# A change to a kernel

A Trainium2 kernel in Tile. Each change is traced through the code before it is run; then its result is given, and at the end why.

## The inputs

From the reference program:

~~~python
D_MODEL = 1024
BATCH = 1
SEQ = 256
DEPTH = 2
N_META = 16
BLOCK = 128
WINDOW = 128
RET_HEADS = 8
RET_QK_DIM = D_MODEL // 16
RET_V_DIM = D_MODEL // 8
ATT_Q_HEADS = 8
ATT_KV_HEADS = 2
ATT_GROUP = ATT_Q_HEADS // ATT_KV_HEADS
ATT_HEAD_DIM = D_MODEL // 16
ROPE_DIM = ATT_HEAD_DIM // 4
ROPE_THETA = 500000.0
XPOS_THETA = 10000.0
D_FF = 4 * D_MODEL
EPS = 1e-6
NEG_INF = -1e30
RET_QK = RET_HEADS * RET_QK_DIM
RET_V = RET_HEADS * RET_V_DIM
ATT_Q = ATT_Q_HEADS * ATT_HEAD_DIM
ATT_KV = ATT_KV_HEADS * ATT_HEAD_DIM
SPLITS = (RET_QK, RET_QK, RET_V, RET_V, ATT_Q, ATT_KV, ATT_KV, D_MODEL, D_MODEL)
D_IN = sum(SPLITS)
kernel_name = "hybrid_retention_swa_gated_encoder"
_drawn_inputs = setup_inputs
def setup_inputs(seed: int = 0) -> dict:
    key = jax.random.key(seed)
    ks = jax.random.split(key, 14)
    f = jnp.float32
    nrm = lambda k, shape, s: jax.random.normal(k, shape, f) * s
    heads = np.arange(RET_HEADS)
    base = np.log(-np.log(1.0 - 2.0 ** (-5.0 - heads))).astype(np.float32)
    return {
        "x": nrm(ks[0], (BATCH, SEQ, D_MODEL), 1.0),
        "meta_tokens": nrm(ks[1], (N_META, D_MODEL), 1.0),
        "w_in": nrm(ks[2], (DEPTH, D_MODEL, D_IN), D_MODEL ** -0.5),
        "w_ret_o": nrm(ks[3], (DEPTH, RET_V, D_MODEL), RET_V ** -0.5),
        "w_att_o": nrm(ks[4], (DEPTH, ATT_Q, D_MODEL), ATT_Q ** -0.5),
        "w_mix_o": nrm(ks[5], (DEPTH, D_MODEL, D_MODEL), D_MODEL ** -0.5),
        "w_ff1": nrm(ks[6], (DEPTH, D_MODEL, D_FF), D_MODEL ** -0.5),
        "w_ff2": nrm(ks[7], (DEPTH, D_FF, D_MODEL), D_FF ** -0.5),
        "norm_mix_pre": 1.0 + nrm(ks[8], (DEPTH, D_MODEL), 0.02),
        "norm_mix_post": 1.0 + nrm(ks[9], (DEPTH, D_MODEL), 0.02),
        "norm_ff_pre": 1.0 + nrm(ks[10], (DEPTH, D_MODEL), 0.02),
        "norm_ff_post": 1.0 + nrm(ks[11], (DEPTH, D_MODEL), 0.02),
        "ret_decay": jnp.asarray(base)[None, None, :] + nrm(ks[12], (DEPTH, 2, RET_HEADS), 0.05),
        "attn_sink": nrm(ks[13], (DEPTH, ATT_Q_HEADS), 0.5),
    }
def setup_inputs(seed=0):
    import zlib
    import numpy as np
    out = dict(_drawn_inputs(seed))
    spreads = {}
    factors = {'norm_ff_pre': 2.819, 'norm_ff_post': 3.083, 'attn_sink': 8.0, 'norm_mix_post': 2.899}
    for name, (base, spread) in spreads.items():
        noise = np.random.default_rng([zlib.crc32(name.encode()), seed]).standard_normal(out[name].shape)
        drawn = base * np.exp(spread * noise) if base else spread * noise
        out[name] = __import__('jax').numpy.asarray(drawn.astype(out[name].dtype))
    for name, factor in factors.items():
        out[name] = (out[name] * factor).astype(out[name].dtype)
    return out
~~~

## The kernel

This version passes the check below.

~~~python
from contextlib import ExitStack
import numpy as np
import concourse.bass as bass
import concourse.tile as tile
from concourse import mybir
from concourse._compat import with_exitstack
F32 = mybir.dt.float32
F32R = mybir.dt.float32r
F16 = mybir.dt.float16
BF16 = mybir.dt.bfloat16
AF = mybir.ActivationFunctionType
ALU = mybir.AluOpType
PSUM = bass.MemoryType.PSUM
P = 128
D = 1024
KD = D // P
SEQ = 256
NM = 16
T = SEQ + NM
DEPTH = 2
WIN = 128
FF = 4 * D
KF = FF // P
UNITS = 46 + 4 + 8 + 8 + 32 + 32
TW = 400
LAG = 4
F = [8, 9, 6, 6, 2, 7, 2, 5, 4]
BEHIND = 4
SUM = 8
LAG0 = 4
WARM = 10
MATS = ["eye", "cen", "o1024", "o128", "blk"]
@with_exitstack
def encoder(ctx: ExitStack, tc: tile.TileContext, order, w, h_in, gains, dec, decm, sink, sinkm, tabs, mats, esel, masks, rel, relm, grow, out):
    nc = tc.nc
    V, A, PE = nc.vector, nc.scalar, nc.tensor
    mul, add, sub, mn = ALU.mult, ALU.add, ALU.subtract, ALU.min
    def pool(name, bufs=1, **kw):
        return ctx.enter_context(tc.tile_pool(name=name, bufs=bufs, **kw))
    const = pool("const")
    big = pool("big")
    ring = pool("ring", 4)
    one = pool("one")
    two = pool("two", 2)
    four = pool("four", 4)
    psum = pool("psum", space=PSUM)
    BANKS = {"a": 3, "s": 2, "t": 2, "o": 1}
    turn = [0]
    def slot(i, name, shape=(KD, T), dt=F32):
        return big.tile([P] + list(shape), dt, tag=f"b{i}", name=name)
    def rows(t):
        return [t[:, k] for k in range(t.shape[1])]
    def half(i, name, dt=F32):
        return rows(slot(i, name, (4, T), dt))
    def bank(tag, shape=None):
        t = psum.tile([P, 512], F32, tag=tag, name="ps_" + tag, bufs=BANKS[tag])
        if shape is None:
            return t
        n = int(np.prod(shape))
        v = t[:, :n]
        if len(shape) == 2:
            v = v.rearrange("p (a b) -> p a b", a=shape[0])
        elif len(shape) == 3:
            v = v.rearrange("p (a b c) -> p a b c", a=shape[0], b=shape[1])
        return v
    def wide():
        turn[0] += 1
        return "asatats"[turn[0] % 7]
    def f(t):
        return t.bitcast(F32)
    def stt(o, a, s, b, op0=mul, op1=mul):
        V.scalar_tensor_tensor(out=o, in0=a, scalar=s, in1=b, op0=op0, op1=op1)
    def split(xh, xl, x):
        A.activation(xh, x, AF.Copy)
        V.tensor_tensor(out=xl, in0=x, in1=f(xh), op=sub)
    def load(ap, dt=F32, name=None):
        t = const.tile(list(ap.shape), dt, name=name)
        nc.sync.dma_start(t, ap)
        return t
    count = {"load": 0}
    raws = []
    held = {}
    rounded = []
    def fetch(parts=1):
        i = count["load"]
        count["load"] += 1
        raw = ring.tile([P, D], F32, tag="raw", name="raw", bufs=3)
        n = D // parts
        cuts = [slice(j * n, (j + 1) * n) for j in range(parts)]
        raws.append((raw, cuts))
        for c in cuts:
            nc.sync.dma_start(raw[:, c], w[i][:, c])
            yield
    def unit(*name):
        i = len(order)
        order.append(name)
        if not raws:
            list(fetch())
        raw, cuts = raws.pop(0)
        wh = ring.tile([P, D], F32R, tag="wh", name="wh")
        wl = ring.tile([P, D], F32R, tag="wl", name="wl")
        for c in cuts:
            if i in held:
                with tc.issue_after(held[i]):
                    A.activation(wh[:, c], raw[:, c], AF.Copy)
            else:
                rounded.append(A.activation(wh[:, c], raw[:, c], AF.Copy).ins)
            V.tensor_tensor(out=wl[:, c], in0=raw[:, c], in1=f(wh[:, c]), op=sub)
        return wh, wl
    def mm3(ps, ah, al, bh, bl, first=True, last=True):
        PE.matmul(ps, ah, bh, start=first, stop=False)
        PE.matmul(ps, ah, bl, start=False, stop=False)
        return PE.matmul(ps, al, bh, start=False, stop=last)
    deferred = []
    def flush():
        while deferred:
            deferred.pop(0)()
    def product(x, c0, tag, *name):
        wh, wl = unit(*name)
        ps = bank(tag, [T])
        for k in range(KD):
            sl = slice(k * P, (k + 1) * P)
            ins = mm3(ps[:, c0:], wh[:, sl], wl[:, sl], x[0][:, k, c0:], x[1][:, k, c0:], k == 0, k == KD - 1)
            if k == LAG and deferred:
                with tc.issue_after(ins.ins):
                    flush()
            yield ins, ps
    def proj(x, c0, tag, *name):
        for _, ps in product(x, c0, tag, *name):
            pass
        return ps
    def newton(y1, x, e, y, w2):
        sq = A.activation(w2, y, AF.Square)
        if e:
            stt(w2, x, e, w2, op0=add)
        else:
            V.tensor_tensor(out=w2, in0=x, in1=w2, op=mul)
        if y1 is not None:
            stt(y1, w2, 3.0, y, op0=sub)
        return sq
    idle = const.tile([P, P], F32, name="idle")
    V.memset(idle, 0.0)
    def warm(n):
        ps = bank("t", [P])
        for _ in range(n):
            tc.keep_in_program_order(PE.matmul(ps, idle, idle, start=True, stop=True))
    def mean(parts, c0):
        ms = bank("o", [T])
        for i, p in enumerate(parts):
            PE.matmul(ms[:, c0:], mat["o1024"], p[:, c0:], start=i == 0, stop=i == len(parts) - 1)
        return ms
    def rsqrt(y1, ms, c0):
        y = two.tile([P, T], F32, tag="t1", name="y")
        w2 = two.tile([P, T], F32, tag="t2", name="w2")
        A.activation(y[:, c0:], ms[:, c0:], AF.Ln)
        A.activation(y[:, c0:], y[:, c0:], AF.Exp, scale=-0.5)
        return y, w2, newton(None if y1 is None else y1[:, c0:], ms[:, c0:], 0.0, y[:, c0:], w2[:, c0:])
    warm(WARM)
    h = const.tile([P, KD, T], F32, name="h")
    g = const.tile([P, DEPTH, 4, KD], F32, name="g")
    heads = [slot(5 + i, "leads", (2, D)) for i in range(2)]
    leads = [heads[j // 2][:, j % 2] for j in range(4)]
    def lead_in(queue, j, c):
        c = slice(512 * c, 512 * c + 512)
        queue.dma_start(leads[j][:, c], w[j][:, c])
    lead_in(nc.scalar, 0, 0)
    nc.sync.dma_start(g, gains)
    nc.sync.dma_start(h[:, 0], h_in[:, 0])
    lead_in(nc.scalar, 0, 1)
    A.preload_act_table_set("natural_log_exp_and_others")
    nc.sync.dma_start(h[:, 1], h_in[:, 1])
    for j in range(1, 4):
        lead_in(nc.sync, j, 0)
        nc.sync.dma_start(h[:, 2 * j:2 * j + 2], h_in[:, 2 * j:2 * j + 2])
        lead_in(nc.sync, j, 1)
    count["load"] = 4
    for _ in range(3):
        list(fetch())
    eps = const.tile([P, 1], F32, name="eps")
    V.memset(eps, 1e-6)
    def square(src, c0):
        sq = two.tile([P, T], F32, tag="sq", name="sq", bufs=3)
        A.activation(sq[:, c0:], src, AF.Square)
        return sq
    def enter(l, n, c0, update):
        x = slot(0, "uh", dt=F32R), slot(1, "ul", dt=F32R)
        ss = one.tile([P, T], F32, tag="ss", name="ss")
        lag = KD if n else LAG0
        def accumulate(k):
            sq = square(h[:, k, c0:], c0)
            if k == 0:
                V.tensor_scalar(out=ss[:, c0:], in0=sq[:, c0:], scalar1=8e-6, scalar2=None, op0=add)
            else:
                V.tensor_tensor(out=ss[:, c0:], in0=ss[:, c0:], in1=sq[:, c0:], op=add)
        for k in range(KD):
            if update:
                update(k)
            gk = g[:, l, n, k:k + 1]
            A.activation(x[0][:, k, c0:], h[:, k, c0:], AF.Copy, scale=gk)
            stt(x[1][:, k, c0:], h[:, k, c0:], gk, f(x[0][:, k, c0:]), op1=sub)
            if k >= lag:
                accumulate(k - lag)
        if update and n == 0:
            for k in range(KD - lag, KD):
                accumulate(k)
        return x, ss, accumulate
    def lead():
        x = slot(0, "uh", dt=F32R), slot(1, "ul", dt=F32R)
        s8 = slot(7, "s8")
        ss = one.tile([P, T], F32, tag="ss", name="ss")
        ps = [bank("asas"[m], [T]) for m in range(4)]
        behind = {}
        def put(e, method, *args, **kw):
            if e in behind:
                with tc.issue_after(behind[e]):
                    ins = method(*args, **kw)
            else:
                ins = method(*args, **kw)
            behind[e] = ins.ins
        def squares(j):
            put("A", A.activation, s8[:, 2 * j:2 * j + 2], h[:, 2 * j:2 * j + 2], AF.Square)
        def add_squares(j):
            put("V", V.scalar_tensor_tensor, out=s8[:, 0:2], in0=s8[:, 0:2], scalar=4e-6 if j == 1 else 0.0, in1=s8[:, 2 * j:2 * j + 2], op0=add, op1=add)
        for k in range(KD):
            j, c = k // 2, slice(k % 2 * 512, k % 2 * 512 + 512)
            if k % 2 == 0:
                order.append(("lead", j))
                wh = ring.tile([P, D], F32R, tag="wh", name="wh")
                wl = ring.tile([P, D], F32R, tag="wl", name="wl")
            gk = g[:, 0, 0, k:k + 1]
            put("A", A.activation, wh[:, c], leads[j][:, c], AF.Copy)
            put("A", A.activation, x[0][:, k], h[:, k], AF.Copy, scale=gk)
            put("V", V.scalar_tensor_tensor, out=x[1][:, k], in0=h[:, k], scalar=gk, in1=f(x[0][:, k]), op0=mul, op1=sub)
            put("V", V.tensor_tensor, out=wl[:, c], in0=leads[j][:, c], in1=f(wh[:, c]), op=sub)
            if k in (3, 5, 7):
                squares((k - 3) // 2)
            if k in (6, 7):
                add_squares(k - 5)
            for m in range(4):
                o = k % 2 * 512 + m * P
                mm3(ps[m], wh[:, o:o + P], wl[:, o:o + P], x[0][:, k], x[1][:, k], k == 0, k == KD - 1)
        squares(3)
        add_squares(3)
        put("V", V.tensor_tensor, out=ss, in0=s8[:, 0], in1=s8[:, 1], op=add)
        return x, ss, ps
    def leave(l, n, c0, products, init=None):
        yg = slot(4, "yg")
        ss = one.tile([P, T], F32, tag="ss", name="ss2")
        for m, ps in products:
            sq = square(ps[:, c0:], c0)
            A.activation(yg[:, m, c0:], ps[:, c0:], AF.Copy, scale=g[:, l, n, m:m + 1])
            if m == 0 and init is None:
                V.tensor_scalar(out=ss[:, c0:], in0=sq[:, c0:], scalar1=8e-6, scalar2=None, op0=add)
            elif m < KD - 1:
                V.tensor_tensor(out=ss[:, c0:], in0=(init if m == 0 else ss)[:, c0:], in1=sq[:, c0:], op=add)
        y1 = one.tile([P, T], F32, tag="rb", name="y1")
        ms = mean([ss, sq], c0)
        warm(10)
        y, w2, sq = rsqrt(None, ms, c0)
        held[len(order) + 3] = sq.ins
        def update(k):
            yk = yg[:, k, c0:]
            if k == 0:
                V.tensor_tensor(out=yk, in0=yk, in1=y[:, c0:], op=mul)
                stt(yk, w2[:, c0:], 3.0, yk, op0=sub)
                stt(h[:, k, c0:], yk, -0.5, h[:, k, c0:], op1=add)
                stt(y1[:, c0:], w2[:, c0:], 3.0, y[:, c0:], op0=sub)
            else:
                stt(yk, yk, -0.5, y1[:, c0:])
                V.tensor_tensor(out=h[:, k, c0:], in0=h[:, k, c0:], in1=yk, op=add)
        return update
    mat = {}
    def zeros(shape, name, dt=F32):
        t = const.tile(shape, dt, name=name)
        nc.gpsimd.memset(f(t) if dt == F32R else t, 0.0)
        return t
    kblk = [zeros([P, 4, 4, 32], f"kblk{i}", F32R) for i in range(3)]
    vblk = zeros([P, 4, 32], "vblk")
    kal = zeros([P, 2, T], "kal", F32R)
    ql1 = zeros([P, 4, T], "ql1", F32R)
    lows, odds = slice(64, 128), (slice(32, 64), slice(96, 128))
    def fourfold(x):
        return x.unsqueeze(1).to_broadcast([x.shape[0], 4, 16])
    def late_constants():
        es_sb = load(esel, name="esel")
        mask = load(masks, BF16, name="mask")
        rel_sb = load(rel, F16, name="rel")
        relm_sb = load(relm, F16, name="relm")
        sk = load(sink, name="sk")
        skm = load(sinkm, name="skm")
        de = load(dec, name="de")
        dem = load(decm, name="dem")
        A.activation(de, de, AF.Exp)
        A.activation(dem, dem, AF.Exp)
        for x in (de, dem):
            V.tensor_scalar(out=x, in0=x, scalar1=-1.0, scalar2=None, op0=mul)
        skn = const.tile(list(sk.shape), F32, name="skn")
        skmn = const.tile(list(skm.shape), F32, name="skmn")
        V.tensor_scalar(out=skn, in0=sk, scalar1=-1.0, scalar2=None, op0=mul)
        V.tensor_scalar(out=skmn, in0=skm, scalar1=-1.0, scalar2=None, op0=mul)
        return es_sb, mask, rel_sb, relm_sb, skn, skmn, de, dem
    XOR16 = [i ^ 16 for i in range(32)]
    XOR8 = [i ^ 8 for i in range(32)]
    for l in range(DEPTH):
        c0 = 16 * l
        if l == 0:
            u, ss, early = lead()
        else:
            u, ss, _ = enter(l, 0, 0, update)
            early = [proj(u, 0, "asas"[i], "v_r", i) for i in range(4)]
        if l == 0:
            mat_sb = load(mats, name="mats")
            mat.update((n, mat_sb[:, i]) for i, n in enumerate(MATS))
        tab = one.tile([P, 4, T], F32, tag="tab", name="tab")
        nc.sync.dma_start(tab, tabs)
        rb = one.tile([P, T], F32, tag="rb", name="rb")
        *_, sq = rsqrt(rb, mean([ss], 0), 0)
        if l == 0:
            held[len(order) + 2] = sq.ins
        early.append(proj(u, 0, "a", "v_r", 4))
        def rotated(ps, base, perm, cc):
            sl = slice(cc, T)
            t1 = two.tile([P, T], F32, tag="t1", name="t1")
            t2 = two.tile([P, T], F32, tag="t2", name="t2")
            V.tensor_tensor(out=t1[:, sl], in0=ps[:, sl], in1=tab[:, base + 1, sl], op=mul)
            V.stream_shuffle(t2[:, sl], t1[:, sl], perm)
            V.tensor_tensor(out=t1[:, sl], in0=ps[:, sl], in1=tab[:, base, sl], op=mul)
            V.tensor_tensor(out=t2[:, sl], in0=t1[:, sl], in1=t2[:, sl], op=add)
            return t2
        pads = slot("10a", "pads", (896,))
        vtm = pads[:, 0:512].rearrange("p (a c k) -> p a c k", a=4, c=4)
        va_pad = [pads[:, 512:704], pads[:, 704:896]]
        V.memset(pads, 0.0)
        vr = slot(2, "vr", (2, D))
        vm = one.tile([P, 8, P], F32R, tag="vm", name="vm")
        if l == 0:
            cst = late_constants()
            m0 = slot(7, "m0", (2176,))
            qblk, pm, pmblk, pmt, ka0 = (m0[:, a:b] for a, b in ((0, 512), (512, 784), (784, 1296), (1296, 1552), (1552, 1824)))
            V.memset(qblk, 0.0)
        es_sb, mask, rel_sb, relm_sb, skn, skmn, de, dem = cst
        ka = [one.tile([P, T], F32R, tag=f"ka{i}", name="ka") for i in range(2)]
        halves = slice(0, 64), slice(64, 128)
        qa = slot(8, "qa", (2, 4, T), F32R)
        vat = one.tile([P, T], F32, tag="vat", name="vat")
        tpv = {}
        def value_r(hh):
            q, m = hh // 4, hh % 4
            if m == 0:
                tpv[q] = bank("s", [4, P]), [bank("t") for _ in range(2)]
            tpm, tps = tpv[q]
            vt = two.tile([P, T], F32, tag="t1", name="vt")
            stt(vt, early.pop(0) if early else proj(u, 0, "a", "v_r", hh), -0.5, rb)
            mine = vtm[:, m]
            V.tensor_copy(mine[:, :, 16 * (m % 2):16 * (m % 2) + 16], fourfold(vt[:, 0:16]))
            def centre():
                PE.matmul(tpm[:, m], mine, mat["cen"], start=True, stop=True)
                for c in range(2):
                    PE.matmul(tps[c][:, m * P:(m + 1) * P], vt[:, 16 + c * P:16 + (c + 1) * P], mat["cen"], start=True, stop=True)
                if m == 3:
                    for c in range(2):
                        A.activation(vr[:, c, q * 512:(q + 1) * 512], tps[c], AF.Copy)
                    A.activation(vm[:, 4 * q:4 * q + 4], tpm, AF.Copy)
                    for r in odds:
                        low = vm[r, 4 * q:4 * q + 4]
                        V.tensor_tensor(out=low, in0=tpm[r], in1=f(low), op=sub)
            deferred.append(centre)
            if early:
                flush()
        def key_a():
            r = rotated(proj(u, 0, "a", "k_a", 0), 2, XOR8, 0)
            for a in range(2):
                for b in range(2):
                    A.activation(ka[a][halves[b]], r[halves[a]], AF.Copy)
            for a in range(2):
                V.tensor_tensor(out=kal[halves[a], a], in0=r[halves[a]], in1=f(ka[a][halves[a]]), op=sub)
            if l == 0:
                V.tensor_copy(ka0, r)
        def query_a(t):
            r = rotated(proj(u, c0, "a", "q_a", t), 2, XOR8, c0)
            for a in range(2):
                hi, lo = halves[a], halves[1 - a]
                A.activation(qa[hi, a, t, c0:], r[hi, c0:], AF.Copy, scale=-0.125)
                stt(qa[lo, a, t, c0:], r[hi, c0:], -0.125, f(qa[hi, a, t, c0:]), op1=sub)
            if l == 0:
                for gg in range(2):
                    rows = slice(64 * gg, 64 * gg + 64)
                    o = P * t + 32 * t + 16 * gg
                    V.tensor_scalar(out=qblk[rows, o:o + 16], in0=r[rows, 0:16], scalar1=-0.125, scalar2=None, op0=mul)
        for hh in range(5):
            value_r(hh)
            if hh in (2, 3):
                stt(tab[:, hh], tab[:, hh], -0.5, rb)
        key_a()
        for i in range(3):
            value_r(5 + i)
            query_a(i)
        stt(vat, proj(u, 0, "a", "v_a", 0), -0.5, rb)
        query_a(3)
        for i in range(2):
            stt(tab[:, i], tab[:, i], -0.5, rb)
        vmp = one.tile([P, P], F32R, tag="vmp", name="vmp")
        for gg in range(2):
            V.tensor_copy(vblk[64 * gg:64 * gg + 64, :, 16 * gg:16 * gg + 16], fourfold(vat[64 * gg:64 * gg + 64, 0:16]))
        tp = bank("t")
        for c in range(2):
            PE.transpose(tp[:, c * P:(c + 1) * P], vat[:, 16 + c * P:16 + (c + 1) * P], mat["eye"])
        PE.transpose(tp[:, 256:384], vblk, mat["eye"])
        for c in range(2):
            V.tensor_copy(va_pad[c].rearrange("p (a b) -> p a b", a=3)[:, 0::2], tp[:, c * P:(c + 1) * P].rearrange("p (a b) -> p a b", a=2))
        V.tensor_copy(vmp, tp[:, 256:384])
        for r in odds:
            V.tensor_tensor(out=vmp[r], in0=tp[r, 256:384], in1=f(vmp[r]), op=sub)
        qk = [slot(3 + i, "qk", (2, 4, T), F32R) if i == 0 else slot(9, "qkl", (2, 4, T), F32R) for i in range(2)]
        ao = slot(5, "ao", (2, 4, T), F32R)
        ql = slot("10b", "ql", (4, T), F32R), ql1
        nc.gpsimd.memset(f(ql[0][halves[1]]), 0.0)
        gt = slot(4, "gt")
        thr = slot(6, "thr")
        gate = {"g_r": rows(gt), "gate_r": rows(thr)}
        queue = []
        for t in range(4):
            queue += [("q_r", t), ("g_r", 2 * t), ("k_r", t), ("g_r", 2 * t + 1)]
        queue += [(n, m) for n in ("gate_r", "gate_a") for m in range(KD)]
        current = []
        anchor = [None]
        def finish(name, i, ps):
            if name in gate:
                if i == len(gate[name]):
                    gate[name] += half("10b", "tha")
                stt(gate[name][i][:, c0:], ps[:, c0:], -0.5, rb[:, c0:])
            else:
                j, cc = (0, c0) if name == "q_r" else (1, 0)
                r = rotated(ps, 0, XOR16, cc)
                for a in range(2):
                    hi, lo = halves[a], halves[1 - a]
                    x = qk[j][hi, a, i, cc:]
                    A.activation(x, r[hi, cc:], AF.Copy)
                    if j:
                        V.tensor_tensor(out=qk[1][lo, a, i, cc:], in0=r[hi, cc:], in1=f(x), op=sub)
                        V.tensor_copy(kblk[a][:, i, :, 16 * a:16 * a + 16], fourfold(f(qk[1][:, a, i, 0:16])))
                        V.tensor_copy(kblk[2][hi, i, :, 16 * a:16 * a + 16], fourfold(f(x[:, 0:16])))
                    else:
                        A.activation(qk[0][lo, a, i, cc:], r[hi, cc:], AF.Copy)
                        V.tensor_tensor(out=ql[a][hi, i, cc:], in0=r[hi, cc:], in1=f(x), op=sub)
        def fill(n):
            for _ in range(n):
                if not current:
                    if not queue:
                        return
                    name, i = queue.pop(0)
                    cc = 0 if name == "k_r" else c0
                    current.append((name, i, product(u, cc, "a", name, i), [0]))
                name, i, gen, done = current[0]
                ins, ps = next(gen)
                anchor[0] = ins.ins
                done[0] += 1
                if done[0] == KD:
                    list(gen)
                    current.pop()
                    finish(name, i, ps)
        def behind():
            return tc.issue_after(anchor[0])
        def softmax(ps, mk, sn, rs):
            m1 = four.tile([P, 1], F32, tag="m1", name="m1")
            sm = four.tile([P, 1], F32, tag="sm", name="sm")
            ex = two.tile([P, T + 1], F32, tag="tt", name="ex")
            A.activation(ps[:, T:T + 1], sn, AF.Copy)
            V.tensor_tensor_reduce(out=ps[:, :T], in0=ps[:, :T], in1=mk, scale=1.0, scalar=sn, op0=add, op1=mn, accum_out=m1)
            A.activation(ex, ps[:, :T + 1], AF.Exp, scale=-1.0, bias=m1, accum_out=sm)
            V.reciprocal(rs, sm)
            return ex
        if l == 0:
            ps = bank("s")
            for t in range(4):
                PE.matmul(ps[:, :T], qblk[:, t * P:(t + 1) * P], ka0, start=t == 0, stop=t == 3)
            rs = four.tile([P, 1], F32, tag="rs", name="rs")
            ex = softmax(ps, mask[:, 2], skmn[:, l:l + 1], rs)
            V.tensor_scalar(out=pm, in0=ex[:, :T], scalar1=rs, scalar2=None, op0=mul)
            for c in range(4):
                V.tensor_tensor(
                    out=pmblk.rearrange("p (t c g k) -> p t c g k", t=4, c=4, g=2)[:, :, c],
                    in0=mat["blk"].rearrange("p (t g k) -> p t g k", t=4, g=2),
                    in1=pm[:, 0:16].unsqueeze(1).unsqueeze(1).to_broadcast([P, 4, 2, 16]),
                    op=mul,
                )
            tp = bank("t", [2, P])
            for c in range(2):
                PE.transpose(tp[:, c], pm[:, 16 + c * P:16 + (c + 1) * P], mat["eye"])
            V.tensor_copy(pmt.rearrange("p (a b) -> p a b", a=2), tp)
        pmk, pns, pts = {}, {}, {}
        def score(hh):
            t, gg = hh // 2, hh % 2
            if gg == 0:
                pmk[t] = two.tile([P, 2, 4, 32], F32, tag="pmk", name="pmk")
            pns[hh] = []
            for it in range(2):
                ps = bank("s")
                sl = slice(16 + it * P, 16 + (it + 1) * P)
                PE.matmul(ps[:, :T], qa[:, gg, t, sl], ka[gg], start=True, stop=False)
                PE.matmul(ps[:, :T], qa[:, gg, t, sl], kal[:, gg], start=False, stop=True)
                rs = four.tile([P, 1], F32, tag="rs", name="rs")
                ex = softmax(ps, mask[:, it], skn[:, l, hh:hh + 1], rs)
                V.tensor_scalar(out=pmk[t][:, it, :, 16 * gg:16 * gg + 16], in0=fourfold(ex[:, 0:16]), scalar1=rs, scalar2=None, op0=mul)
                pn = four.tile([P, SEQ], F32, tag="sd", name="pn")
                A.activation(pn, ex[:, 16:T], AF.Copy, scale=rs)
                pns[hh].append(pn)
        def turned(hh):
            tp = bank("t", [2, 2, P])
            for it in range(2):
                for c in range(2):
                    PE.transpose(tp[:, c, it], pns[hh][it][:, c * P:(c + 1) * P], mat["eye"])
            pt = four.tile([P, 2, T], F32, tag="pt", name="pt", bufs=3)
            A.activation(pt[:, :, 16:].rearrange("p c (i q) -> p c i q", i=2), tp, AF.Copy)
            if l == 0:
                V.tensor_copy(pt[:, :, 0:16], pmt.rearrange("p (a b) -> p a b", a=2)[:, :, 16 * hh:16 * hh + 16])
            pts[hh] = pt
            if hh % 2:
                t = hh // 2
                tp = bank("t", [T])
                for it in range(2):
                    PE.transpose(tp[:, 16 + it * P:16 + (it + 1) * P], pmk[t][:, it], mat["eye"])
                if l == 0:
                    PE.matmul(tp[:, 0:16], pmblk[:, P * t:P * t + P], es_sb, start=True, stop=True)
                ptm = two.tile([P, T], F32R, tag="tb", name="ptm")
                A.activation(ptm[:, c0:], tp[:, c0:], AF.Copy)
                V.tensor_tensor(out=ptm[lows, c0:], in0=tp[lows, c0:], in1=f(ptm[lows, c0:]), op=sub)
                pmk[t] = ptm
        def attended(t):
            po = bank("o", [T])
            for gg in range(2):
                for c in range(2):
                    PE.matmul(po[:, c0:], va_pad[c][:, 64 * gg:64 * gg + P], pts[2 * t + gg][:, c, c0:], start=gg == 0 and c == 0, stop=False)
            PE.matmul(po[:, c0:], vmp, pmk[t][:, c0:], start=False, stop=True)
            A.activation(ao[:, 0, t, c0:], po[:, c0:], AF.Copy)
            V.tensor_tensor(out=ao[:, 1, t, c0:], in0=po[:, c0:], in1=f(ao[:, 0, t, c0:]), op=sub)
        if l:
            fill(F[8])
            with behind():
                score(0)
        else:
            score(0)
        fill(F[0])
        for hh in range(8):
            with behind():
                if hh < 7:
                    score(hh + 1)
                turned(hh)
            fill(F[1])
            if hh % 2:
                with behind():
                    attended(hh // 2)
            fill(F[2])
        while current or len(queue) > 16:
            fill(1)
        tg = slot(8, "tg")
        A.activation(tg[:, :, c0:], gt[:, :, c0:], AF.Tanh, scale=0.5)
        tc.keep_in_program_order(A.preload_act_table_set("natural_log_exp_and_others"))
        tha = gate["gate_a"] = half("10a", "tha")
        tm = one.tile([P, 4, T], F32R, tag="tab", name="tm")
        def meta(t):
            x = two.tile([P, T], F32, tag="t1", name="tmx")
            A.activation(x[:, c0:], relm_sb[:, 0, c0:], AF.Exp, scale=dem[:, l, 0, t:t + 1])
            if c0 == 0:
                tb = two.tile([P, P], F32, tag="tb", name="tb")
                A.activation(tb[:, :16], relm_sb[:, 1, :16], AF.Exp, scale=dem[:, l, 1, t:t + 1])
                V.tensor_tensor(out=x[:, :16], in0=x[:, :16], in1=tb[:, :16], op=mul)
            ps = bank("s", [T])
            for i, q in enumerate((qk[0][:, 0, t], qk[0][:, 1, t], ql[0][:, t], ql[1][:, t])):
                PE.matmul(ps[:, c0:], kblk[min(i, 2)][:, t], q[:, c0:], start=i == 0, stop=i == 3)
            stt(x[:, c0:], ps[:, c0:], 0.125, x[:, c0:])
            A.activation(tm[:, t, c0:], x[:, c0:], AF.Copy)
            V.tensor_tensor(out=tm[lows, t, c0:], in0=x[lows, c0:], in1=f(tm[lows, t, c0:]), op=sub)
        sds, pos, pvs = {}, {}, {}
        def similar(hh):
            gg, t = hh % 2, hh // 2
            tt = two.tile([P, TW], F32, tag="tt", name="tt")
            tb = two.tile([P, P], F32, tag="tb", name="tb")
            A.activation(tt[:, 144:], rel_sb[:, 0, 144:], AF.Exp, scale=de[:, l, 0, hh:hh + 1])
            A.activation(tt[:, :144], rel_sb[:, 1, :144], AF.Exp, scale=de[:, l, 1, hh:hh + 1])
            A.activation(tb, rel_sb[:, 1, 144:144 + P], AF.Exp, scale=de[:, l, 1, hh:hh + 1])
            V.tensor_tensor(out=tt[:, 144:144 + P], in0=tt[:, 144:144 + P], in1=tb, op=mul)
            sds[hh] = []
            for c in range(2):
                ps = bank("s")
                sl = slice(16 + c * P, 16 + (c + 1) * P)
                PE.matmul(ps[:, c0:T], qk[1][:, gg, t, sl], qk[0][:, gg, t, c0:], start=True, stop=False)
                PE.matmul(ps[:, c0:T], qk[1][:, gg, t, sl], ql[gg][:, t, c0:], start=False, stop=True)
                sd = four.tile([P, T], F32, tag="sd", name="sd")
                o = c0 + P - P * c
                stt(sd[:, c0:], ps[:, c0:T], 0.125, tt[:, o:o + T - c0])
                sds[hh].append(sd)
        def retained(hh):
            t = hh // 2
            po = pos[hh] = bank("ot"[hh % 2], [T])
            for c in range(2):
                PE.matmul(po[:, c0:], vr[:, c, hh * P:(hh + 1) * P], sds[hh][c][:, c0:], start=c == 0, stop=False)
            PE.matmul(po[:, c0:], vm[:, hh], tm[:, t, c0:], start=False, stop=True)
            pvs[hh] = square(po[:, c0:], c0)
        def normed(hh):
            pv = bank("t", [T])
            PE.matmul(pv[:, c0:], mat["o128"], pvs[hh][:, c0:], start=True, stop=True)
            y = two.tile([P, T], F32, tag="t1", name="vy")
            w2 = two.tile([P, T], F32, tag="t2", name="vw")
            A.activation(y[:, c0:], pv[:, c0:], AF.Ln, bias=eps)
            last = A.activation(y[:, c0:], y[:, c0:], AF.Exp, scale=-0.5)
            newton(w2[:, c0:], pv[:, c0:], 1e-6, y[:, c0:], w2[:, c0:])
            stt(w2[:, c0:], w2[:, c0:], -0.25, gt[:, hh, c0:])
            V.tensor_tensor(out=w2[:, c0:], in0=pos[hh][:, c0:], in1=w2[:, c0:], op=mul)
            split(rh[:, hh, c0:], rl[:, hh, c0:], w2[:, c0:])
            return last
        similar(0)
        fill(F[3])
        with behind():
            meta(0)
        fill(F[4])
        for hh in range(8):
            with behind():
                if hh < 7:
                    similar(hh + 1)
                retained(hh)
            fill(F[7])
            if hh == 0:
                for m in range(KD):
                    stt(gt[:, m, c0:], tg[:, m, c0:], 1.0, gt[:, m, c0:], op0=add)
                rh, rl = slot(7, "rh", dt=F32R), slot(8, "rl", dt=F32R)
            if hh % 2 and hh < 7:
                with behind():
                    meta((hh + 1) // 2)
            fill(F[6])
            with behind():
                last = normed(hh)
            fill(F[5])
        while queue or current:
            fill(1)
        with tc.issue_after(last.ins):
            A.activation(thr[:, :, c0:], thr[:, :, c0:], AF.Tanh, scale=0.5)
            for x in tha:
                A.activation(x[:, c0:], x[:, c0:], AF.Tanh, scale=0.5)
        tc.keep_in_program_order(A.preload_act_table_set("natural_log_exp_and_others"))
        for m2 in range(4):
            wh, wl = unit("att_o", m2)
            for i in range(2):
                m = 2 * m2 + i
                ps = bank(wide(), [T])
                for k in range(4):
                    sl = slice((4 * i + k) * P, (4 * i + k + 1) * P)
                    mm3(ps[:, c0:], wh[:, sl], wl[:, sl], ao[:, 0, k, c0:], ao[:, 1, k, c0:], k == 0, k == 3)
                stt(tha[m][:, c0:], tha[m][:, c0:], 1.0, ps[:, c0:], op0=add)
        z = slot(2, "zh", dt=F32R), slot(3, "zl", dt=F32R)
        for m in range(KD):
            ps = proj((rh, rl), c0, wide(), "ret_o", m)
            stt(thr[:, m, c0:], thr[:, m, c0:], 1.0, ps[:, c0:], op0=add)
            V.tensor_tensor(out=tha[m][:, c0:], in0=tha[m][:, c0:], in1=thr[:, m, c0:], op=add)
            A.activation(z[0][:, m, c0:], tha[m][:, c0:], AF.Copy, scale=0.5)
            stt(z[1][:, m, c0:], tha[m][:, c0:], 0.5, f(z[0][:, m, c0:]), op1=sub)
        def mixed():
            pair = [product(z, c0, wide(), "mix", m) for m in range(2)]
            for p in pair:
                for _ in range(KD - 1):
                    next(p)
            for m in range(KD):
                *_, (_, ps) = pair[m] if m < 2 else product(z, c0, wide(), "mix", m)
                yield m, ps
        update = leave(l, 1, c0, mixed())
        u, ss, accumulate = enter(l, 2, c0, update)
        fs, behind = [], []
        def squared(ps, fh, fl):
            t1 = two.tile([P, T], F32, tag="t1", name="ft")
            t2 = two.tile([P, T], F32, tag="t2", name="ft2")
            A.activation(t1[:, c0:], ps[:, c0:], AF.Relu)
            A.activation(t2[:, c0:], t1[:, c0:], AF.Square)
            split(fh, fl, t2[:, c0:])
        for m in range(KF):
            if m % KD == 0:
                a, b = ((5, 7), (8, 9), (6, 10), (2, 3))[m // KD]
                fs.append((rows(slot(a, "fh", dt=F32R)), half("10a", "fl", F32R) + half("10b", "fl", F32R) if b == 10 else rows(slot(b, "fl", dt=F32R))))
            ps = proj(u, c0, wide(), "ff1", m)
            if l == 0 and 0 <= m - SUM < KD:
                accumulate(m - SUM)
            if l == 0 and m == SUM + KD:
                e2 = one.tile([P, T], F32, tag="rb", name="e2")
                A.activation(e2, mean([ss], c0), AF.Square, scale=8e-6 ** 0.5)
            behind.append((ps, fs[-1][0][m % KD][:, c0:], fs[-1][1][m % KD][:, c0:]))
            if len(behind) > BEHIND:
                squared(*behind.pop(0))
        while behind:
            squared(*behind.pop(0))
        if l == 0:
            def ff2():
                for m in range(KD):
                    ps = bank(wide(), [T])
                    for q in range(4):
                        wh, wl = unit("ff2", m, q)
                        for k in range(KD):
                            sl = slice(k * P, (k + 1) * P)
                            mm3(ps[:, c0:], wh[:, sl], wl[:, sl], fs[q][0][k][:, c0:], fs[q][1][k][:, c0:], q == 0 and k == 0, q == 3 and k == KD - 1)
                    yield m, ps
            update = leave(l, 3, c0, ff2(), e2)
    ht = slot(4, "ht", (2, D))
    for i in range(2):
        for j in range(2):
            tp = bank(wide(), [4, P])
            for k in range(4):
                PE.transpose(tp[:, k], h[:, 4 * j + k, NM + i * P:NM + (i + 1) * P], mat["eye"])
            A.activation(ht[:, i, j * 512:(j + 1) * 512].rearrange("p (a b) -> p a b", a=4), tp, AF.Copy)
    yt = slot(0, "yt", (2, D))
    gj = slot(1, "gj", (2, D))
    gr, junk = gj[:, 0], gj[:, 1]
    nc.sync.dma_start(gr, grow)
    hs = const.tile([P, 2], F32, name="hs")
    for i in range(2):
        A.activation(junk, ht[:, i], AF.Square, accum_out=hs[:, i:i + 1])
    V.tensor_scalar(out=hs, in0=hs, scalar1=1.0 / D, scalar2=1e-6, op0=mul, op1=add)
    ex2 = const.tile([P, 2], F32, name="ex2")
    stt(ex2, hs, 1e-6, hs)
    ysum = const.tile([P, 2, 2], F32, name="ysum")
    yr = const.tile([P, 2], F32, name="yr")
    def scaled(i):
        x = four.tile([P, 1], F32, tag="x", name="x")
        y = four.tile([P, 1], F32, tag="y", name="y")
        e, s = ex2[:, i:i + 1], ysum[:, i, 1:2]
        A.activation(y, s, AF.Ln, bias=e, scale=1.0 / D)
        A.activation(y, y, AF.Exp, scale=-0.5)
        stt(x, s, 1.0 / D, e, op1=add)
        V.tensor_scalar(out=x, in0=x, scalar1=y, scalar2=y, op0=mul, op1=mul)
        stt(yr[:, i:i + 1], x, 3.0, y, op0=sub)
    for j in range(2):
        pss = [bank(wide()) for _ in range(2)]
        def half(i, uu, wh, wl):
            for k in range(2):
                kk = 2 * uu + k
                sl = slice(k * 512, (k + 1) * 512)
                tk = slice(NM + i * P, NM + (i + 1) * P)
                xh, xl = (fs[kk // KD][b][kk % KD][:, tk] for b in range(2))
                PE.matmul(pss[i], xh, wh[:, sl], start=kk == 0, stop=False)
                PE.matmul(pss[i], xh, wl[:, sl], start=False, stop=False)
                PE.matmul(pss[i], xl, wh[:, sl], start=False, stop=kk == KF - 1)
        late = []
        for uu in range(KF // 2):
            wu = unit("ff2t", j, uu)
            half(0, uu, *wu)
            if j == 1 and uu >= KF // 2 - 3:
                late.append((uu, wu))
            else:
                half(1, uu, *wu)
        for uu, wu in late:
            half(1, uu, *wu)
        for i in range(2):
            sl = slice(j * 512, (j + 1) * 512)
            A.activation(junk[:, :512], pss[i], AF.Square, accum_out=ysum[:, i, j:j + 1])
            if j == 0:
                stt(ex2[:, i:i + 1], ysum[:, i, 0:1], 1.0 / D, ex2[:, i:i + 1], op1=add)
            else:
                scaled(i)
            stt(yt[:, i, sl], pss[i], -0.5, gr[:, sl])
    for i in range(2):
        for a, b in ((0, 512), (512, 768), (768, 1024)) if i else ((0, 512), (512, 1024)):
            sl = slice(a, b)
            stt(yt[:, i, sl], yt[:, i, sl], yr[:, i:i + 1], ht[:, i, sl], op1=add)
            (nc.scalar if i and a == 512 else nc.sync).dma_start(out[i * P:(i + 1) * P, sl], yt[:, i, sl])
def _shape_constants():
    f4 = np.float32
    pos = np.arange(T).astype(f4)
    def cs(theta, rot):
        fr = np.power(f4(theta), -np.arange(0, rot, 2, dtype=f4) / f4(rot)).astype(f4)
        ang = (pos[:, None] * fr[None, :]).astype(f4)
        return np.cos(ang).astype(f4).T, np.sin(ang).astype(f4).T
    tabs = np.zeros((P, 4, T), f4)
    c, s = cs(10000.0, 64)
    for hb in range(2):
        for half in range(2):
            b = 64 * hb + 32 * half
            fr = slice(16 * half, 16 * half + 16)
            tabs[b:b + 16, 0] = c[fr]
            tabs[b + 16:b + 32, 0] = c[fr]
            tabs[b:b + 16, 1] = s[fr]
            tabs[b + 16:b + 32, 1] = -s[fr]
    c, s = cs(500000.0, 16)
    tabs[:, 2] = 1.0
    for hb in range(2):
        b = 64 * hb
        tabs[b:b + 8, 2] = c
        tabs[b + 8:b + 16, 2] = c
        tabs[b:b + 8, 3] = s
        tabs[b + 8:b + 16, 3] = -s
    eye = np.eye(P, dtype=f4)
    mats = np.stack([
        eye,
        eye - f4(1.0 / P),
        np.full((P, P), 1.0 / D, f4),
        np.full((P, P), 1.0 / P, f4),
        np.kron(np.eye(8, dtype=f4), np.ones((16, 16), f4)),
    ], axis=1)
    esel = np.tile(np.eye(16, dtype=f4), (8, 1))
    key = np.arange(T)
    masks = np.zeros((P, 3, T), f4)
    qpos = np.stack([NM + np.arange(P), NM + P + np.arange(P), np.tile(np.arange(16), 8)], 1)
    ok = (key[None, None, :] < NM) | (np.abs(qpos[:, :, None] - key[None, None, :]) <= WIN)
    masks[~ok] = 1e30
    masks = masks.astype(mybir.dt.np(BF16))
    r = np.arange(TW)[None, :] - 144 - np.arange(P)[:, None]
    rel = np.stack([np.maximum(r, 0), np.maximum(-r, 0)], 1).astype(np.float16)
    r = np.arange(T)[None, :] - np.tile(np.arange(16), 8)[:, None]
    relm = np.stack([np.maximum(r, 0), np.maximum(-r, 0)], 1).astype(np.float16)
    return dict(tabs=tabs, mats=mats, esel=esel, masks=masks, rel=rel, relm=relm)
def _weights(order, w_in, w_ret_o, w_att_o, w_mix_o, w_ff1, w_ff2):
    perm = np.concatenate([np.arange(0, 16), np.arange(32, 48), np.arange(16, 32), np.arange(48, 64)])
    rp = (64 * np.arange(8)[:, None] + perm[None, :]).reshape(-1)
    heads = np.stack([np.arange(4), np.arange(4) + 4], 1).reshape(-1)
    ap = (64 * heads[:, None] + np.arange(64)[None, :]).reshape(-1)
    def tiles(a):
        kk, n = a.shape
        return a.reshape(kk // P, P, n // P, P).transpose(2, 1, 0, 3).reshape(-1, P, kk)
    layers = []
    for l in range(DEPTH):
        names = ["q_r", "k_r", "v_r", "g_r", "q_a", "k_a", "v_a", "gate_r", "gate_a"]
        src = dict(zip(names, np.split(w_in[l], np.cumsum([512, 512, 1024, 1024, 512, 128, 128, 1024]), axis=1)))
        src["q_r"], src["k_r"], src["q_a"] = src["q_r"][:, rp], src["k_r"][:, rp], src["q_a"][:, ap]
        src |= {"ret_o": w_ret_o[l], "mix": w_mix_o[l], "ff1": w_ff1[l]}
        src = {n: tiles(x) for n, x in src.items()}
        src["lead"] = src["v_r"][:4].reshape(4, P, 4, 2, P).transpose(2, 1, 3, 0, 4).reshape(4, P, D)
        src["att_o"] = tiles(w_att_o[l][ap]).reshape(4, 2, P, 512).transpose(0, 2, 1, 3).reshape(4, P, D)
        src["ff2"] = tiles(w_ff2[l]).reshape(8, P, 4, D).transpose(0, 2, 1, 3)
        src["ff2t"] = w_ff2[l].reshape(16, 2, P, 2, 512).transpose(3, 0, 2, 1, 4).reshape(2, 16, P, D)
        layers.append(src)
    return np.stack([layers[i // UNITS][name][tuple(at)] for i, (name, *at) in enumerate(order)])
def kernel(**inputs):
    import concourse.bacc as _bacc
    from concourse.bass_utils import run_bass_kernel_spmd as _run
    a = {k: np.asarray(v) for k, v in inputs.items()}
    hcat = np.concatenate([a["meta_tokens"], a["x"][0]], axis=0)
    gains = np.stack([a["norm_mix_pre"], a["norm_mix_post"], a["norm_ff_pre"], a["norm_ff_post"]], 1)
    heads = np.stack([np.arange(4), np.arange(4) + 4], 1).reshape(-1)
    sink = a["attn_sink"][:, heads]
    dec = a["ret_decay"]
    arrays = {
        "h_in": hcat.reshape(T, KD, P).transpose(2, 1, 0),
        "gains": gains.reshape(DEPTH, 4, KD, P).transpose(3, 0, 1, 2),
        "dec": np.broadcast_to(dec[None], (P, DEPTH, 2, 8)),
        "decm": np.tile(np.repeat(dec.reshape(DEPTH, 2, 4, 2).transpose(3, 0, 1, 2), 16, axis=0), (4, 1, 1, 1)),
        "sink": np.broadcast_to(sink[None], (P, DEPTH, 8)),
        "sinkm": np.repeat(sink.T, 16, axis=0),
    }
    arrays |= _shape_constants()
    arrays["grow"] = np.broadcast_to(a["norm_ff_post"][DEPTH - 1][None], (P, D))
    nc = _bacc.Bacc("TRN2", target_bir_lowering=False, num_devices=1)
    args = [nc.dram_tensor("in_w", (DEPTH * UNITS, P, D), F32, kind="ExternalInput").ap()]
    feed = {}
    for n, x in arrays.items():
        x = feed[f"in_{n}"] = np.ascontiguousarray(x)
        args.append(nc.dram_tensor(f"in_{n}", x.shape, mybir.dt.from_np(x.dtype), kind="ExternalInput").ap())
    args.append(nc.dram_tensor("out_0", (SEQ, D), F32, kind="ExternalOutput").ap())
    order = []
    with tile.TileContext(nc) as tc:
        encoder(tc, order, *args)
    feed["in_w"] = _weights(order, a["w_in"], a["w_ret_o"], a["w_att_o"], a["w_mix_o"], a["w_ff1"], a["w_ff2"])
    r = _run(nc, [feed], core_ids=[0])
    return r.results[0]["out_0"].reshape(1, SEQ, D)
~~~

## The check

Each version is built for the chip and then run in the instruction-level simulator with its race detector on. The run must end, and the outputs must be finite and agree with the reference within bounds. A version can fail by a data race, a semaphore race, a deadlock, NaN or inf, wrong values, a read of memory that it has not written, or a refusal by the build. The simulator fills memory that was never written with NaN and refuses most reads of bytes that still belong to an earlier tile. Tile gives a tile its slot at its first write; tiles of one tag take their slots in the order in which the code first writes them, while other ready work may be reordered; a deadlock over slots is found when the kernel is built.

## Change 1, to the kernel above

~~~diff
--- before.py
+++ after.py
@@ -33,7 +33,7 @@
 @with_exitstack
 def encoder(ctx: ExitStack, tc: tile.TileContext, order, w, h_in, gains, dec, decm, sink, sinkm, tabs, mats, esel, masks, rel, relm, grow, out):
     nc = tc.nc
-    V, A, PE = nc.vector, nc.scalar, nc.tensor
+    V, A, PE, G = nc.vector, nc.scalar, nc.tensor, nc.gpsimd
     mul, add, sub, mn = ALU.mult, ALU.add, ALU.subtract, ALU.min
     def pool(name, bufs=1, **kw):
         return ctx.enter_context(tc.tile_pool(name=name, bufs=bufs, **kw))
@@ -80,7 +80,6 @@
     count = {"load": 0}
     raws = []
     held = {}
-    rounded = []
     def fetch(parts=1):
         i = count["load"]
         count["load"] += 1
@@ -100,12 +99,11 @@
         wh = ring.tile([P, D], F32R, tag="wh", name="wh")
         wl = ring.tile([P, D], F32R, tag="wl", name="wl")
         for c in cuts:
-            if i in held:
-                with tc.issue_after(held[i]):
-                    A.activation(wh[:, c], raw[:, c], AF.Copy)
-            else:
-                rounded.append(A.activation(wh[:, c], raw[:, c], AF.Copy).ins)
-            V.tensor_tensor(out=wl[:, c], in0=raw[:, c], in1=f(wh[:, c]), op=sub)
+            with ExitStack() as later:
+                for ins in held.get(i, ()):
+                    later.enter_context(tc.issue_after(ins))
+                A.activation(wh[:, c], raw[:, c], AF.Copy)
+                V.tensor_tensor(out=wl[:, c], in0=raw[:, c], in1=f(wh[:, c]), op=sub)
         return wh, wl
     def mm3(ps, ah, al, bh, bl, first=True, last=True):
         PE.matmul(ps, ah, bh, start=first, stop=False)
@@ -242,6 +240,7 @@
         squares(3)
         add_squares(3)
         put("V", V.tensor_tensor, out=ss, in0=s8[:, 0], in1=s8[:, 1], op=add)
+        held[len(order)] = [behind["V"]]
         return x, ss, ps
     def leave(l, n, c0, products, init=None):
         yg = slot(4, "yg")
@@ -257,7 +256,7 @@
         ms = mean([ss, sq], c0)
         warm(10)
         y, w2, sq = rsqrt(None, ms, c0)
-        held[len(order) + 3] = sq.ins
+        held[len(order) + 3] = [sq.ins]
         def update(k):
             yk = yg[:, k, c0:]
             if k == 0:
@@ -316,8 +315,12 @@
         rb = one.tile([P, T], F32, tag="rb", name="rb")
         *_, sq = rsqrt(rb, mean([ss], 0), 0)
         if l == 0:
-            held[len(order) + 2] = sq.ins
+            held[len(order) + 2] = [sq.ins]
         early.append(proj(u, 0, "a", "v_r", 4))
+        ready = {}
+        if l == 0:
+            ready[5] = one.tile([P, T], F32, tag="vat", name="vt5")
+            stt(ready[5], proj(u, 0, "t", "v_r", 5), -0.5, rb)
         def rotated(ps, base, perm, cc):
             sl = slice(cc, T)
             t1 = two.tile([P, T], F32, tag="t1", name="t1")
@@ -327,9 +330,9 @@
             V.tensor_tensor(out=t1[:, sl], in0=ps[:, sl], in1=tab[:, base, sl], op=mul)
             V.tensor_tensor(out=t2[:, sl], in0=t1[:, sl], in1=t2[:, sl], op=add)
             return t2
-        pads = slot("10a", "pads", (896,))
+        pads = slot("10a", "pads", (768,))
         vtm = pads[:, 0:512].rearrange("p (a c k) -> p a c k", a=4, c=4)
-        va_pad = [pads[:, 512:704], pads[:, 704:896]]
+        va = [pads[:, 512 + P * c:512 + P * (c + 1)].rearrange("p (a b) -> p a b", a=2) for c in range(2)]
         V.memset(pads, 0.0)
         vr = slot(2, "vr", (2, D))
         vm = one.tile([P, 8, P], F32R, tag="vm", name="vm")
@@ -349,10 +352,12 @@
             if m == 0:
                 tpv[q] = bank("s", [4, P]), [bank("t") for _ in range(2)]
             tpm, tps = tpv[q]
-            vt = two.tile([P, T], F32, tag="t1", name="vt")
-            stt(vt, early.pop(0) if early else proj(u, 0, "a", "v_r", hh), -0.5, rb)
+            vt = ready.get(hh)
+            if vt is None:
+                vt = two.tile([P, T], F32, tag="t1", name="vt")
+                stt(vt, early.pop(0) if early else proj(u, 0, "a", "v_r", hh), -0.5, rb)
             mine = vtm[:, m]
-            V.tensor_copy(mine[:, :, 16 * (m % 2):16 * (m % 2) + 16], fourfold(vt[:, 0:16]))
+            G.tensor_copy(mine[:, :, 16 * (m % 2):16 * (m % 2) + 16], fourfold(vt[:, 0:16]))
             def centre():
                 PE.matmul(tpm[:, m], mine, mat["cen"], start=True, stop=True)
                 for c in range(2):
@@ -386,7 +391,7 @@
                 for gg in range(2):
                     rows = slice(64 * gg, 64 * gg + 64)
                     o = P * t + 32 * t + 16 * gg
-                    V.tensor_scalar(out=qblk[rows, o:o + 16], in0=r[rows, 0:16], scalar1=-0.125, scalar2=None, op0=mul)
+                    G.tensor_scalar(out=qblk[rows, o:o + 16], in0=r[rows, 0:16], scalar1=-0.125, scalar2=None, op0=mul)
         for hh in range(5):
             value_r(hh)
             if hh in (2, 3):
@@ -401,13 +406,13 @@
             stt(tab[:, i], tab[:, i], -0.5, rb)
         vmp = one.tile([P, P], F32R, tag="vmp", name="vmp")
         for gg in range(2):
-            V.tensor_copy(vblk[64 * gg:64 * gg + 64, :, 16 * gg:16 * gg + 16], fourfold(vat[64 * gg:64 * gg + 64, 0:16]))
+            G.tensor_copy(vblk[64 * gg:64 * gg + 64, :, 16 * gg:16 * gg + 16], fourfold(vat[64 * gg:64 * gg + 64, 0:16]))
         tp = bank("t")
         for c in range(2):
             PE.transpose(tp[:, c * P:(c + 1) * P], vat[:, 16 + c * P:16 + (c + 1) * P], mat["eye"])
         PE.transpose(tp[:, 256:384], vblk, mat["eye"])
         for c in range(2):
-            V.tensor_copy(va_pad[c].rearrange("p (a b) -> p a b", a=3)[:, 0::2], tp[:, c * P:(c + 1) * P].rearrange("p (a b) -> p a b", a=2))
+            V.tensor_copy(va[c], tp[:, c * P:(c + 1) * P].rearrange("p (a b) -> p a b", a=2))
         V.tensor_copy(vmp, tp[:, 256:384])
         for r in odds:
             V.tensor_tensor(out=vmp[r], in0=tp[r, 256:384], in1=f(vmp[r]), op=sub)
@@ -438,8 +443,8 @@
                     A.activation(x, r[hi, cc:], AF.Copy)
                     if j:
                         V.tensor_tensor(out=qk[1][lo, a, i, cc:], in0=r[hi, cc:], in1=f(x), op=sub)
-                        V.tensor_copy(kblk[a][:, i, :, 16 * a:16 * a + 16], fourfold(f(qk[1][:, a, i, 0:16])))
-                        V.tensor_copy(kblk[2][hi, i, :, 16 * a:16 * a + 16], fourfold(f(x[:, 0:16])))
+                        G.tensor_copy(kblk[a][:, i, :, 16 * a:16 * a + 16], fourfold(f(qk[1][:, a, i, 0:16])))
+                        G.tensor_copy(kblk[2][hi, i, :, 16 * a:16 * a + 16], fourfold(f(x[:, 0:16])))
                     else:
                         A.activation(qk[0][lo, a, i, cc:], r[hi, cc:], AF.Copy)
                         V.tensor_tensor(out=ql[a][hi, i, cc:], in0=r[hi, cc:], in1=f(x), op=sub)
@@ -501,7 +506,7 @@
                 PE.matmul(ps[:, :T], qa[:, gg, t, sl], kal[:, gg], start=False, stop=True)
                 rs = four.tile([P, 1], F32, tag="rs", name="rs")
                 ex = softmax(ps, mask[:, it], skn[:, l, hh:hh + 1], rs)
-                V.tensor_scalar(out=pmk[t][:, it, :, 16 * gg:16 * gg + 16], in0=fourfold(ex[:, 0:16]), scalar1=rs, scalar2=None, op0=mul)
+                G.tensor_scalar(out=pmk[t][:, it, :, 16 * gg:16 * gg + 16], in0=fourfold(ex[:, 0:16]), scalar1=rs, scalar2=None, op0=mul)
                 pn = four.tile([P, SEQ], F32, tag="sd", name="pn")
                 A.activation(pn, ex[:, 16:T], AF.Copy, scale=rs)
                 pns[hh].append(pn)
@@ -513,7 +518,7 @@
             pt = four.tile([P, 2, T], F32, tag="pt", name="pt", bufs=3)
             A.activation(pt[:, :, 16:].rearrange("p c (i q) -> p c i q", i=2), tp, AF.Copy)
             if l == 0:
-                V.tensor_copy(pt[:, :, 0:16], pmt.rearrange("p (a b) -> p a b", a=2)[:, :, 16 * hh:16 * hh + 16])
+                G.tensor_copy(pt[:, :, 0:16], pmt.rearrange("p (a b) -> p a b", a=2)[:, :, 16 * hh:16 * hh + 16])
             pts[hh] = pt
             if hh % 2:
                 t = hh // 2
@@ -528,9 +533,9 @@
                 pmk[t] = ptm
         def attended(t):
             po = bank("o", [T])
-            for gg in range(2):
-                for c in range(2):
-                    PE.matmul(po[:, c0:], va_pad[c][:, 64 * gg:64 * gg + P], pts[2 * t + gg][:, c, c0:], start=gg == 0 and c == 0, stop=False)
+            for c in range(2):
+                for gg in range(2):
+                    PE.matmul(po[halves[gg], c0:], va[c][:, gg], pts[2 * t + gg][:, c, c0:], start=c == 0, stop=False)
             PE.matmul(po[:, c0:], vmp, pmk[t][:, c0:], start=False, stop=True)
             A.activation(ao[:, 0, t, c0:], po[:, c0:], AF.Copy)
             V.tensor_tensor(out=ao[:, 1, t, c0:], in0=po[:, c0:], in1=f(ao[:, 0, t, c0:]), op=sub)
~~~

### Trace

1. The diff in order.
   - `G = nc.gpsimd` is added.
   - `rounded` goes. `unit` now opens an `ExitStack` over the list `held.get(i, ())`, and the `wl` subtraction joins the scope.
   - `lead` sets `held[len(order)] = [behind["V"]]`; the other two entries become lists.
   - In layer 0, `ready[5]` (tag `vat`, 1 slot) is filled from `v_r` 5 through a bank of tag `t`.
   - `pads` shrinks from 896 to 768 columns. `va_pad` becomes `va`, two [P,2,64] views at columns 512 and 640.
   - `value_r` takes `ready` first. The copies into `vtm`, `qblk`, `vblk`, `kblk`, `pmk` and the head of `pt` move to `G`.
   - `attended` writes `po[halves[gg]]` with 64-column stationary operands, `c` outermost.

2. `unit`, indices and lists. `lead` appends four names, so `held[4]` names the `ss` addition on V. After `rsqrt`, `len(order)` is still 4, so `held[6]` names the Square on A. Units 4, 5, 6 are now `v_r` 4, `v_r` 5 and `k_a`, because `value_r(0..4)` only pops `early`. Each entry is an iterable of instructions, as the loop `for ins in held.get(i, ())` needs. Could an edge point forward? The target of `held[4]` is traced at the end of `lead`, before unit 4, and the edge of `held[6]` points at a Square traced before unit 4. In later `leave` calls the Square precedes the unit three places on. Every edge points backwards, and it binds only instructions on the target's engine. No name reads `rounded`.

3. Weight order. Does unit 5 read the right raw tile? Loads start at 4, three are prefetched as 4, 5, 6, and `raws.pop(0)` is FIFO. `order.append(("v_r", 5))` is at index 5 and `_weights` builds row 5 from `order`. `value_r(5)` no longer calls `proj`, so `v_r` 5 is consumed once. In layer 1 `ready` is empty and `proj` runs as before; per layer the unit count is unchanged.

4. The `t` bank for `v_r` 5. Tag `t` has two slots. `warm(WARM)` used one earlier; `v_r` 5 takes one, and its only reader is the stt into `ready[5]`. `value_r(0)` calls `bank("t")` twice, first written by `centre`. Can `centre` 0 wait for something behind it? The stt of `ready[5]` needs `rb` and the product, both traced earlier; `rb` comes from `mean` in bank `o` and `rsqrt` on V and A. `centre` 0 also needs an `s` slot held by `early[1]`, freed by the stt of `value_r(1)`, which needs the second `t1` slot and `rb`, not `centre` 0. At that time the `a` banks hold `early[0]`, `early[2]` and `v_r` 4; `v_r` 5 does not need one. The chain ends without a loop.

5. The single `vat` slot. First writes in code order: `vt5`, then `vat` at `stt(vat, proj(...,"v_a",0),...)`. The readers of `vt5` are the G copy in `value_r(5)` and `centre` 5, which sits in `deferred`. Is `centre` 5 traced before `vat` is written? `value_r(5)` appends it with `early` empty, then `query_a(0)` runs a product and flushes at `k == LAG`. The `vat` write comes after `value_r(7)` and `query_a(2)`. The last read of `vt5` therefore precedes the write. `centre` 4 had been flushed in `key_a`. In layer 1 only `vat` uses the tag.

6. `pads` and `va`. `vtm` keeps columns 0–511; `va[0]` is 512–639 and `va[1]` 640–767, so 768 is exact. `V.memset(pads, 0.0)` covers all of it. The copy into `va[c]` has shape [P,2,64] against `tp[:, c*P:(c+1)*P]` split into two of 64: matching. No remaining line names `va_pad`. The tag `b10a` has other tiles of 4×272 columns, so the slot size stays.

7. Pool operands. The Trainium skill's PSUM page says GpSimd cannot touch PSUM, so each moved read is checked.
   - `vt` is SBUF (`t1` or `vat`), not `early`'s bank.
   - `r` is `t2`, SBUF.
   - `vat` is SBUF.
   - `qk[1]` is SBUF.
   - `ex` is tag `tt`, SBUF, and `rs` a [P,1] SBUF tile.
   - `pmt` is a view of `m0`, SBUF.
   
   Outputs are `pads`, `qblk`, `vblk`, `kblk`, `pmk` and `pt`, all SBUF. `V.tensor_copy(va[c], tp...)`, which reads PSUM, stayed on V, and so did `vmp` and the subtraction into `ptm`. The patterns are at most partition plus two dims, with a zero-step read from `fourfold`.

8. Stale bytes between Pool cores. The GPSIMD page warns that consecutive Pool instructions do not order the eight cores. The Pool memsets of `kblk` and `vblk` precede Pool copies on the same partitions; elementwise work keeps core k on its own 16 partitions in both. No moved copy reads another Pool output. Consumers on PE, and producers on A and V, cross engines, where Tile places the semaphores. For `kblk[a]`, `qk[1]` is written by A on `hi` and V on `lo` before the G copy, and both are tracked.

9. The F32R destinations of `kblk`. Could an unrounded value reach a matmul through G? The sources are `qk[1]`, itself an F32R tile: the high half rounded by A, the residual rounded by V. The copy moves already rounded values. Whether the builder takes a GpSimd copy with an F32R output is not shown by a printed line; the earlier gpsimd memset was given `f(t)`, which leaves a small doubt.

10. `attended` by hand. Formerly `va_pad[c][:, 0:128]` was [v0 | 0] and `[:, 64:192]` was [0 | v1]; rows 0–63 took head 0, rows 64–127 head 1. Now, for `c=0`: gg 0 with start writes partitions 0–63, gg 1 with start writes 64–127. For `c=1` both accumulate. Then `vmp` accumulates over 128 rows. Does the second start clear the first group's bits? The PSUM page gives the zero region as the bank times the written quadrants: 0–1 and 2–3, disjoint. At `c=1` the bits are set and sums add; all four quadrants are set when `vmp` comes. Shapes: lhsT [128,64], rhs [128,T−c0], out [64,T−c0], start partition 0 or 64, both legal column tiles. All use K=128, so no two row tiles meet in the bank.

11. Partial tiles. `pmk[t]` is filled by four G writes, (it, gg), each 16 of 32 columns in four repeats, covering the whole tile before `PE.transpose`. `pt[:, :, 0:16]` is written by G and columns 16 on by A. `qblk` has V's memset first. Nothing is read unwritten.

12. Weighing. No fault was followed to a failure. The riskiest new access is the pair of half-bank accumulation starts in `po`, closed by the quadrant-wise zero region with `start=c == 0`; next is the reuse of `vat`, closed by the flush in `query_a(0)`. What remains is builder acceptance of Pool writes to F32R. The forecast is that the version passes.

Verdict before the run: it passes the check (chance of passing: 84 in 100).

### Result

The version passed the check.

## Why change 1 passed

A near version deadlocked:

~~~text
DeadlockException: Deadlock detected!
Tile vt_401 (needed by I-402, InstTensorScalarPtr from kernel.py::72) is waiting for a slot of tag 't1' of pool 'two' (bufs=2); all of that tag's slots are held by vt_389, vt_395.
Tile ps_t_388 (needed by I-394, InstMatmult from kernel.py::361) is waiting for a slot of tag 't' of pool 'psum' (bufs=2); all of that tag's slots are held by ps_t_327, ps_t_387.
Tile ps_a_480 (needed by I-481, InstMatmult from kernel.py::111) is waiting for a slot of tag 'a' of pool 'psum' (bufs=3); all of that tag's slots are held by ps_a_134, ps_a_298, ps_a_433.
[cut]
~~~

From that version to this one (the hunks that bear on the fault; 4 others are left out):

~~~diff
--- before.py
+++ after.py
@@ -317,8 +316,10 @@
         *_, sq = rsqrt(rb, mean([ss], 0), 0)
         if l == 0:
-            held[len(order) + 2] = sq.ins
+            held[len(order) + 2] = [sq.ins]
         early.append(proj(u, 0, "a", "v_r", 4))
+        ready = {}
         if l == 0:
-            early.append(proj(u, 0, "t", "v_r", 5))
+            ready[5] = one.tile([P, T], F32, tag="vat", name="vt5")
+            stt(ready[5], proj(u, 0, "t", "v_r", 5), -0.5, rb)
         def rotated(ps, base, perm, cc):
             sl = slice(cc, T)
@@ -352,6 +353,8 @@
                 tpv[q] = bank("s", [4, P]), [bank("t") for _ in range(2)]
             tpm, tps = tpv[q]
-            vt = two.tile([P, T], F32, tag="t1", name="vt")
-            stt(vt, early.pop(0) if early else proj(u, 0, "a", "v_r", hh), -0.5, rb)
+            vt = ready.get(hh)
+            if vt is None:
+                vt = two.tile([P, T], F32, tag="t1", name="vt")
+                stt(vt, early.pop(0) if early else proj(u, 0, "a", "v_r", hh), -0.5, rb)
             mine = vtm[:, m]
             G.tensor_copy(mine[:, :, 16 * (m % 2):16 * (m % 2) + 16], fourfold(vt[:, 0:16]))
~~~

The pass holds most narrowly at the two `t` banks. `lead` has taken four banks, `v_r` 4 a third of tag `a`, and `v_r` 5 takes one of the two of tag `t`. `value_r(0)` then wants both: `[bank("t") for _ in range(2)]`.

In the near version `early.append(proj(u, 0, "t", "v_r", 5))` left that bank waiting for the stt of `value_r(5)`. The message fits: `ps_t_388` finds the slots held by `ps_t_327` (likely `v_r` 5) and `ps_t_387` (likely `tps[0]`). So `centre` 0 cannot finish, `vt_389` and `vt_395` (likely heads 0 and 1) keep both `t1` slots, and `vt_401` (likely head 2) cannot be written. The stt that would free `ps_t_327` comes later in the order of `t1`. That is a ring. The wait of `ps_a_480` is likely downstream.

Here `stt(ready[5], proj(u, 0, "t", "v_r", 5), -0.5, rb)` is the bank's only reader. It stands before `value_r(0)`, writes tag `vat` instead of `t1`, and needs only `rb` and its product. `vt = ready.get(hh)` then skips `t1` for head 5. The deciding rule, slots given at first write and in code order within a tag, is stated with the check and borne out by the message.

The trace in hindsight. The forecast was right. Step 4 decided it: "its only reader is the stt into `ready[5]`", and the chain through `rb`, `t1` and `s` ends without a loop. Step 5 rightly puts the flush of `centre` 5 before the write of `vat`.

Step 8 is false: "elementwise work keeps core k on its own 16 partitions in both". The `vblk` memset starts at partition 0, so partitions 64 to 79 belong to core 4; the copy with `gg` 1 starts at 64, so they belong to core 0. `kblk[2][hi]` with `a` 1 is alike. The simulator pass does not settle that order on a chip (not run).

Step 9 left open whether the builder accepts Pool copies into F32R tiles; the result settles that it does.

To carry over. When a projection is computed ahead into a PSUM tag that later code needs in full, check that its reader is traced before that code and that the reader's output does not use a tag whose slots wait on that same code.
